# A change to a kernel

A Trainium2 kernel in raw Bass. Each change is traced through the code before it is run; then its result is given, and at the end why.

## The inputs

From the reference program:

~~~python
D_MODEL = 1024
BATCH = 1
SEQ = 256
DEPTH = 2
GRID_W = 64
N_HEADS = 16
N_KV_HEADS = 4
HEAD_DIM = D_MODEL // N_HEADS
GROUP = N_HEADS // N_KV_HEADS
Q_BLOCK = 128
ROPE_THETA = 10000.0
ATTN_QKV = N_HEADS * HEAD_DIM + 2 * N_KV_HEADS * HEAD_DIM
GLA_HEADS = 4
GLA_DK = D_MODEL // 2 // GLA_HEADS
GLA_DV = D_MODEL // GLA_HEADS
GLA_QK = GLA_HEADS * GLA_DK
GLA_V = GLA_HEADS * GLA_DV
GATE_RANK = 16
GATE_TAU = 16.0
GLA_CHUNK = 64
GLA_IN = 2 * GLA_QK + 2 * GLA_V + 2 * GATE_RANK
D_FF = 4 * D_MODEL
N_MIXERS = 2
N_ATTN = (DEPTH + 1) // 2
N_GLA = DEPTH // 2
EPS = 1e-6
N_ATTN_HEADS = 8
ATTN_HEAD_DIM = 64
ATTN_WIDTH = N_ATTN_HEADS * ATTN_HEAD_DIM
MOBA_BLOCK = 256
MOBA_TOPK = 3
Q_CHUNK = 16
CONV_WIDTH = 512
CONV_K = 3
N_BRANCH = 2
SPLIT_SIZES = (ATTN_WIDTH, ATTN_WIDTH, ATTN_WIDTH, CONV_WIDTH, CONV_WIDTH, CONV_WIDTH, D_MODEL, D_MODEL)
IN_COLS = sum(SPLIT_SIZES)
SPLIT_POINTS = tuple(int(s) for s in np.cumsum(SPLIT_SIZES)[:-1])
PEER_HEADS = 8
def setup_inputs(seed=0):
    out = dict(first_inputs(seed))
    for name, value in second_inputs(seed + 1).items():
        if name != "x":
            out[name + "_2"] = value
    return out
def setup_inputs(seed=0):
    import zlib
    import numpy as np
    out = dict(_drawn_inputs(seed))
    spreads = {}
    factors = {'attn_q_norm': 3.731, 'attn_k_norm': 3.43, 'norm2_g_2': 2.878, 'final_g_2': 2.91}
    for name, (base, spread) in spreads.items():
        noise = np.random.default_rng([zlib.crc32(name.encode()), seed]).standard_normal(out[name].shape)
        drawn = base * np.exp(spread * noise) if base else spread * noise
        out[name] = __import__('jax').numpy.asarray(drawn.astype(out[name].dtype))
    for name, factor in factors.items():
        out[name] = (out[name] * factor).astype(out[name].dtype)
    return out
~~~

## The kernel

This version passes the check below. Parts that the changes do not touch are left out, as marked.

~~~python
import math
from contextlib import ExitStack, contextmanager
import numpy as np
import concourse.bass as bass
from concourse import mybir
ALU = mybir.AluOpType
ACT = mybir.ActivationFunctionType
AX = mybir.AxisListType
F32 = mybir.dt.float32
F32R = mybir.dt.float32r
U32 = mybir.dt.uint32
P = 128
D = 1024
S = 256
T = S // P
KC = D // P
HALF = 512
EPS = 1e-6
SLOTS = 4
PANEL = 4096
PIECE = PANEL // 4
PIECES = 3
N_HEADS, N_KV, HD = 16, 4, 64
QK_HEADS = N_HEADS + N_KV
GLA_H, GLA_DK, GLA_DV, CHUNK, RANK = 4, 128, 256, 64, 16
# ... lines 26 to 30 left out
ADA = 6 * D
PH, NKEYS, DKEY, TOPK = 8, 128, 128, 16
EXPERTS = NKEYS * NKEYS
STAGE_SEMS = 150
POOL_SEMS = 200
MASKED = -1e30
GONE = -3.0e38
class Chain:
    def __init__(self, eng, sem):
        self.eng, self.sem, self.n = eng, sem, 0
    def __call__(self, ins):
        self.n += 1
        ins.then_inc(self.sem, 1)
        self.eng.wait_ge(self.sem, self.n)
        return ins
    def several(self, *many):
        for ins in many:
            self.n += 1
            ins.then_inc(self.sem, 1)
        self.eng.wait_ge(self.sem, self.n)
    def clear(self):
        self.eng.sem_clear(self.sem)
# ... lines 53 to 58 left out
class Stage:
    def __init__(self, nc, K, mem, name):
        K.stages += 1
        self.nc, self.K, self.mem, self.name, self.used = nc, K, mem, f"{name}{K.stages}", 0
    def sb(self, name, shape, dt=F32):
        return self.mem.enter_context(self.nc.sbuf_tensor(f"{self.name}_{name}", shape, dt))
    def ps(self, name, shape, dt=F32):
        return self.mem.enter_context(self.nc.psum_tensor(f"{self.name}_{name}", shape, dt))
    def sem(self, name):
        self.used += 1
        return self.mem.enter_context(self.nc.semaphore(f"{self.name}_{name}", num=STAGE_SEMS + self.used - 1))
    def pool_sem(self, name):
        self.K.pool_sems += 1
        return self.mem.enter_context(self.nc.semaphore(f"{self.name}_{name}",
                                                        num=POOL_SEMS + self.K.pool_sems - 1))
# ... lines 74 to 76 left out
def stage(nc, K, name):
    with ExitStack() as mem:
        st = Stage(nc, K, mem, name)
        yield st
        nc.all_engine_barrier(sems_to_clear=range(STAGE_SEMS, STAGE_SEMS + st.used))
def columns(w, n):
    return w[:, n * HALF:(n + 1) * HALF].rearrange("(k p) n -> p k n", p=P)
def ring_view(K, slot, k=KC):
# ... lines 85 to 91 stand in the diff
        if split_done is None:
            assert before < K.used
        elif before >= first:
            dma.wait_ge(split_done, 4 * (before - first) + 4)
        dma.dma_start(ring_view(K, K.loaded % SLOTS, k), src).then_inc(K.ring_in[K.loaded % SLOTS], 16)
# ... lines 97 to 101 left out
def arrived(i):
    return 16 * (i // SLOTS + 1)
class Parts:
    def __init__(self, mem, nc, name, shape):
        self.hi, self.lo = (mem.enter_context(nc.sbuf_tensor(f"{name}_{n}", shape, F32R)) for n in ("hi", "lo"))
def rest_of(dve, out_lo, a, hi):
    return dve.tensor_tensor(out_lo, a, hi.bitcast(F32), ALU.subtract)
def three_passes(pe, out, lhs, rhs, at, to, start, stop, **more):
    pe.matmul(out, at(lhs.hi), to(rhs.hi), start=start, stop=False, **more)
    pe.matmul(out, at(lhs.hi), to(rhs.lo), start=False, stop=False, **more)
    return pe.matmul(out, at(lhs.lo), to(rhs.hi), start=False, stop=stop, **more)
def setup(nc, K, A, first_panels):
    with stage(nc, K, "setup") as st:
        rows = st.sb("rows", [KC, P])
        cols = st.ps("cols", [P, HALF])
        loaded, zeroed, made, turned, gpsimd_own = map(
            st.sem, ("loaded", "zeroed", "made", "turned", "gpsimd_own"))
        with nc.Block(no_gpsimd_drain=True) as block:
            @block.sync
            def _(sp):
                sp.dma_start(K.x[:], A.x[0].rearrange("(t p) d -> p t d", p=P)).then_inc(loaded, 16)
                sp.dma_start(rows[:], A.c_2.rearrange("a (k p) -> (a k) p", p=P)).then_inc(loaded, 16)
                start_panels(sp, K, first_panels)
                sp.wait_ge(loaded, 16 * 2)
# ... lines 126 to 138 left out
            def _(pe):
                pe.wait_ge(loaded, 16 * 2)
                pe.wait_ge(made, 1)
                pe.transpose(cols[:, 0:KC], rows[:], K.ident[0:KC, 0:KC]).then_inc(turned, 1)
            @block.vector
            def _(dve):
                dve.memset(K.layer_base[:], 0.0).then_inc(zeroed, 1)
                dve.wait_ge(turned, 1)
                dve.tensor_copy(K.c_cols[:], cols[:, 0:KC]).then_inc(zeroed, 1)
                dve.wait_ge(zeroed, 2)
def give(pe, K, to, layer, n):
    for b in range(2):
        mm = pe.matmul(to[:, b * HALF:(b + 1) * HALF], K.select[:, n, :],
                       K.ada[:, bass.ds(layer * D + b * HALF, HALF)], start=True, stop=True)
    return mm
class Conditions:
    def __init__(self, st, K, csum, bias, layer):
        self.K, self.csum, self.source, self.layer = K, csum, bias, layer
        self.ps = st.ps("cond", [P, 2, HALF])
        self.bias = st.sb("cond_bias", [6, D])
        self.loaded, self.done = st.sem("cond_loaded"), st.sem("cond_done")
    def sync(self, sp):
        sp.dma_start(self.bias[:], self.source.rearrange("(r n) -> r n", r=6)).then_inc(self.loaded, 16)
    def tensor(self, pe):
        for b in range(2):
            for r in range(6):
                c = r * D + b * HALF
                mm = pe.matmul(self.ps[0:6, b, :], self.K.pick[:, r, :], self.csum[:, c:c + HALF],
                               start=r == 0, stop=r == 5)
        mm.then_inc(self.done, 1)
    def vector(self, dve):
        dve.wait_ge(self.loaded, 16)
# ... lines 171 to 177 stand in the diff
        rows = st.sb("rows", [P, D])
        ssq, ms, std, rstd = (st.sb(n, [P, T]) for n in ("ssq", "ms", "std", "rstd"))
        tp = st.ps("tp", [P, 2 * T, HALF])
        squares = tp[:].rearrange("p (t b) n -> p t (b n)", t=T)
        if modulate is not None:
            given = st.ps("given", [P, 2, D])
        ms_done, std_done, xn_done, turned, hi_done, loaded, stored, given_done, dve_own = map(
            st.sem, ("ms_done", "std_done", "xn_done", "turned", "hi_done", "loaded",
                     "stored", "given_done", "dve_own"))
        def halves(a, n):
            t, h = n // 2, n % 2
            return a[:, 4 * h:4 * h + 4, t * P:(t + 1) * P]
        def bank(n):
            return tp[:, n, :].rearrange("p (k n) -> p k n", k=4)
        with nc.Block(no_gpsimd_drain=True) as block:
            @block.sync
# ... lines 194 to 199 stand in the diff
                    for t in range(T):
                        sp.wait_ge(xn_done, 2 * t + 2)
                        sp.dma_start(out[0][t * P:(t + 1) * P, :], xn[:, t, :]).then_inc(stored, 16)
                    sp.wait_ge(stored, 16 * T)
            @block.scalar
            def _(act):
                act.wait_ge(ms_done, 1)
                act.activation(std[:], ms[:], ACT.Sqrt).then_inc(std_done, 1)
# ... lines 208 to 213 stand in the diff
                own.several(*(dve.tensor_tensor_reduce(squares[:, t, :], K.x[:, t, :], K.x[:, t, :], 1.0, 0.0,
                                                       ALU.mult, ALU.add, ssq[:, t:t + 1]) for t in range(T)))
                dve.tensor_scalar(ms[:], ssq[:], 1.0 / D, EPS, ALU.mult, ALU.add).then_inc(ms_done, 1)
                if modulate is not None:
                    dve.wait_ge(loaded, 16)
                    dve.wait_ge(given_done, 1)
# ... lines 220 to 225 left out
                else:
                    dve.wait_ge(given_done, 2)
# ... lines 228 to 237 left out
                            dve.tensor_tensor(xn[:, t, f:f + HALF], xn[:, t, f:f + HALF],
                                              given[:, 1, f:f + HALF], ALU.add).then_inc(xn_done, 1)
# ... lines 240 to 245 stand in the diff
            def _(pe):
                if modulate is not None:
                    for n in range(2):
# ... lines 249 to 255 stand in the diff
                        f = (4 * h + k) * P
                        mm = pe.transpose(tp[:, n, k * P:(k + 1) * P], xn[:, t, f:f + P], K.ident[:])
                    mm.then_inc(turned, 1)
def split_piece(act, K, w, i, c, piece, piece_free, hi_done):
    if c == 0:
        act.wait_ge(K.ring_in[i % SLOTS], arrived(i))
    if piece >= PIECES:
        act.wait_ge(piece_free, piece - PIECES + 1)
    act.activation(w.hi[:, piece % PIECES, :], K.ring[:, i % SLOTS, c * PIECE:(c + 1) * PIECE],
                   ACT.Copy).then_inc(hi_done, 1)
def chunk_of(K, i, m):
    return ring_view(K, i % SLOTS)[:, :, m * P:(m + 1) * P]
def rest_of_piece(dve, K, w, i, c, piece, hi_done, split_done):
    dve.wait_ge(hi_done, piece + 1)
    rest_of(dve, w.lo[:, piece % PIECES, :], K.ring[:, i % SLOTS, c * PIECE:(c + 1) * PIECE],
            w.hi[:, piece % PIECES, :]).then_inc(split_done, 1)
def project(nc, K, lhs, kinds, evacuate, own_panels=(), following=()):
    panels = take_panels(K, len(kinds))
    with stage(nc, K, "project") as st:
        w = Parts(st.mem, nc, st.name, [P, PIECES, PIECE])
        ps = st.ps("ps", [P, 2, 4, HALF])
        hi_done, split_done, piece_used, bank_free = map(
            st.sem, ("hi_done", "split_done", "piece_used", "bank_free"))
        with nc.Block(no_gpsimd_drain=True) as block:
            @block.sync
            def _(sp):
                start_panels(sp, K, own_panels, split_done, panels[0])
                start_panels(sp, K, following, split_done, panels[0])
            @block.tensor
            def _(pe):
                for n, kind in enumerate(kinds):
                    if n >= 2:
                        pe.wait_ge(bank_free, 2 * (n - 2) + 2)
                    for c in range(4):
                        piece = 4 * n + c
                        pe.wait_ge(split_done, piece + 1)
# ... lines 292 to 321 left out
            def _(dve):
                for n, i in enumerate(panels):
                    for c in range(4):
                        rest_of_piece(dve, K, w, i, c, 4 * n + c, hi_done, split_done)
# ... lines 326 to 328 left out
        side = side_of(st)
# ... lines 330 to 337 left out
        loaded, squared, ms_done, std_done, rotated, turned, moved, dve_own = map(
            st.sem, ("loaded", "squared", "ms_done", "std_done", "rotated", "turned", "moved", "dve_own"))
        with nc.Block(no_gpsimd_drain=True) as block:
            @block.sync
            def _(sp):
                sp.dma_start(gains[:, 0, :], A.attn_q_norm[0:1, :].partition_broadcast(P)).then_inc(loaded, 16)
                sp.dma_start(gains[:, 1, :], A.attn_k_norm[0:1, :].partition_broadcast(P)).then_inc(loaded, 16)
                sp.dma_start(table[:], A.rope_table.rearrange("(t p) a d -> p t a d", p=P)).then_inc(loaded, 16)
            @block.gpsimd
            def _(pool):
                side.gpsimd(pool)
# ... lines 349 to 411 left out
def attend(nc, K, heads, scale, q_of, k_of, v_of, oT, far=None, side_of=None, panels=()):
# ... lines 413 to 421 left out
        scored, bias_done, shift_done, exp_done, normed, turned, moved, pv_done, o_hi, o_moved, dve_own = map(
            st.sem, ("scored", "bias_done", "shift_done", "exp_done", "normed", "turned", "moved",
                     "pv_done", "o_hi", "o_moved", "dve_own"))
        side = side_of(st) if side_of else None
        with nc.Block(no_gpsimd_drain=True) as block:
            @block.sync
            def _(sp):
                if side:
                    side.sync(sp)
                start_panels(sp, K, panels)
            @block.gpsimd
            def _(pool):
                if side:
                    side.gpsimd(pool)
# ... lines 436 to 544 left out
def mlp(nc, K, hT, w_in, w_out, conditions, following=()):
    PAIRS = D_FF // HALF
# ... lines 547 to 549 left out
    panels = take_panels(K, 2 * PAIRS)
# ... lines 551 to 553 left out
    K.loaded = panels[0] + 2 * PAIRS
    csum, ccols, w_ada = conditions
    HALVES = 2 * ADA // HALF
    STEPS = KC // 2
# ... lines 558 to 577 left out
        def by_row(a):
            return a.rearrange("p (k n) -> p k n", k=KC)
# ... lines 580 to 594 left out
            def _(pool):
                def load(n, slot):
                    src = w_ada.rearrange("(a k p) n -> p a k n", a=2, p=P)[:, slot, :, bass.ds(n * HALF, HALF)]
                    pool.dma_start(ada_half[:, slot, :, :], src).then_inc(ada_in[slot], 16)
                for slot in range(2):
                    load(0, slot)
                with pool.Fori(1, HALVES // 2) as j:
                    for slot in range(2):
                        pool.wait_ge(summed, STEPS * (2 * j + (slot - 1)))
                        load(j, slot)
# ... lines 605 to 733 left out
            def _(sp):
                sp.dma_start(wz[:], A.gla_w_in[0][:, z0:z0 + 2 * RANK].rearrange("(k p) n -> p k n", p=P)
                             ).then_inc(loaded, 16)
                sp.wait_ge(cleared, 1)
                for r in range(2):
                    sp.dma_start(up[RANK * r:RANK * (r + 1), r, :], A.gla_w_gate_up[0][r]).then_inc(up_loaded, 16)
                sp.dma_start(up[2 * RANK:2 * RANK + 1, :, :], A.gla_b_gate).then_inc(up_loaded, 16)
# ... lines 741 to 766 left out
            def _(act):
                own = Chain(act, act_own)
                for n in range(4):
                    act.wait_ge(logit_done, n + 1)
                    own(act.activation(size[:, n, :], logit[:, n, :], ACT.Abs))
                for n in range(4):
                    own(act.activation(e[:, n, :], size[:, n, :], ACT.Exp, scale=-1.0))
                for n in range(4):
                    act.activation(ln[:, n, :], e[:, n, :], ACT.Ln, bias=1.0).then_inc(ln_done, 1)
def gla_scan(nc, K, q, k, v, logg, o):
    empty = [(K.loaded + n) % SLOTS for n in range(2)]
    assert K.loaded - K.used <= SLOTS - 2
    with stage(nc, K, "gla_scan") as st:
# ... lines 780 to 789 left out
        wide = st.ps("wide", [P, 8, HALF])
        sums, turn = wide[:, 0:4, :], wide[:, 4:8, :]
        made, decayed, summed, exped, gated, turned, moved, pool_own, dve_own = map(
            st.sem, ("made", "decayed", "summed", "exped", "gated", "turned", "moved", "pool_own", "dve_own"))
# ... lines 794 to 801 left out
        with nc.Block(no_gpsimd_drain=True) as block:
# ... lines 803 to 938 left out
            def _(dve):
# ... lines 940 to 949 left out
                for h in range(GLA_H):
# ... lines 951 to 962 left out
                    for r in range(2):
                        for i, n in enumerate(order[r]):
                            u = 3 * r + i
                            chunk = update(r, i)
                            to = state[:, h % 2, r, i, :]
                            if i == 0:
                                dve.tensor_copy(to, chunk).then_inc(stated, 1)
# ... lines 970 to 974 left out
def gla_out(nc, K, A, o, gate, oT, panels, side_of):
    with stage(nc, K, "gla_out") as st:
        gain = st.sb("gain", [P, GLA_DV])
# ... lines 978 to 980 left out
        side = side_of(st)
        loaded, squared, ms_done, std_done, gated, turned, hi_done, dve_own = map(
            st.sem, ("loaded", "squared", "ms_done", "std_done", "gated", "turned", "hi_done", "dve_own"))
        def halves(a, n):
            t, h = n // 2, n % 2
            return a[:, 4 * h:4 * h + 4, t * P:(t + 1) * P]
        def bank(n):
            return tp[:, n, :].rearrange("p (k n) -> p k n", k=4)
        with nc.Block(no_gpsimd_drain=True) as block:
            @block.sync
            def _(sp):
                sp.dma_start(gain[:], A.gla_out_norm[0:1, :].partition_broadcast(P)).then_inc(loaded, 16)
                side.sync(sp)
                start_panels(sp, K, panels)
            @block.scalar
            def _(act):
                act.activation(squares[:].rearrange("p t (h d) -> p t h d", h=GLA_H), o[:],
                               ACT.Square).then_inc(squared, 1)
                act.wait_ge(ms_done, 1)
                act.activation(std[:], ms[:], ACT.Sqrt).then_inc(std_done, 1)
                for n in range(2 * T):
                    act.wait_ge(turned, n + 1)
                    act.activation(halves(oT.hi, n), bank(n), ACT.Copy).then_inc(hi_done, 1)
            @block.vector
            def _(dve):
# ... lines 1006 to 1021 left out
                for n in range(2 * T):
                    dve.wait_ge(hi_done, n + 1)
# ... lines 1024 to 1026 left out
            def _(pe):
                side.tensor(pe)
                for n in range(2 * T):
                    t, h = n // 2, n % 2
                    pe.wait_ge(gated, t + 1)
                    for k in range(4):
                        f = 4 * h + k
# ... lines 1034 to 1042 stand in the diff
            scaled, factor = (st.sb(n, [P, 2, HALF]) for n in ("scaled", "factor"))
            given = st.ps("given", [P, D])
        hi_done, split_done, piece_used, given_done, factor_done, dve_own = map(
            st.sem, ("hi_done", "split_done", "piece_used", "given_done", "factor_done", "dve_own"))
        with nc.Block(no_gpsimd_drain=True) as block:
            @block.sync
            def _(sp):
                start_panels(sp, K, following, split_done, panels[0])
            @block.tensor
# ... lines 1052 to 1061 stand in the diff
                            for t in range(T):
                                mm = three_passes(pe, ps[:, 2 * n + t, :], lhs, w,
                                                  lambda x: x[:, k, t * P:(t + 1) * P],
                                                  lambda x: x[:, a, kk * HALF:(kk + 1) * HALF],
                                                  start=k == 0, stop=k == KC - 1)
                        mm.then_inc(piece_used, 1)
            @block.scalar
# ... lines 1069 to 1075 stand in the diff
                                       ACT.Copy).then_inc(factor_done, 1)
            @block.vector
            def _(dve):
                own = Chain(dve, dve_own)
                def add(n):
                    dve.wait_ge(piece_used, 4 * n + 4)
                    if scale is not None:
                        dve.wait_ge(factor_done, 1)
# ... lines 1084 to 1096 left out
def block_one(nc, K, A):
    gains = A.norm_mix, A.norm_mlp
    def gain(kind, layer):
        return gains[kind][layer:layer + 1, :]
    def wide(w, panels):
        return [(columns(w, n), KC) for n in panels]
    def pairs(layer, numbers):
        w_in, w_out = A.mlp_w_in[layer], A.mlp_w_out[layer]
# ... lines 1105 to 1112 left out
    with ExitStack() as mem:
        def sb(name, shape):
            return mem.enter_context(nc.sbuf_tensor(name, shape, F32))
        hT = Parts(mem, nc, "attn_hT", [P, KC, S])
        norm(nc, K, gain(0, 0), hT=hT, panels=wide(w_qkv, range(3)) + wide(w_o, range(1)))
# ... lines 1118 to 1120 left out
        project(nc, K, hT, ["tokens"] * 3,
                lambda act, n, t, ps: act.activation(qkv[:, t, n * HALF:(n + 1) * HALF], ps, ACT.Copy),
                following=wide(w_o, range(1, 2)) + pairs(0, range(1)))
# ... lines 1124 to 1130 left out
        residual(nc, K, hT, following=pairs(0, range(1, 2)))
    with ExitStack() as conds:
        csum = conds.enter_context(nc.sbuf_tensor("csum0", [P, ADA], F32))
        with ExitStack() as mem:
            hT = Parts(mem, nc, "mlp0_hT", [P, KC, S])
            norm(nc, K, gain(1, 0), hT=hT)
            mlp(nc, K, hT, A.mlp_w_in[0], A.mlp_w_out[0], conditions(0, csum), following=wide(w_gla, range(SLOTS)))
        with ExitStack() as mem:
            def sb(name, shape):
                return mem.enter_context(nc.sbuf_tensor(name, shape, F32))
# ... lines 1141 to 1161 left out
    with nc.sbuf_tensor("csum1", [P, ADA], F32) as csum:
# ... lines 1163 to 1169 left out
    def __init__(self, st, K):
        self.K = K
        self.whole = st.sb("whole", [P, T, S], mybir.dt.int32)
        self.few = st.sb("few", [P, TOPK], mybir.dt.int32)
        self.own_sem = st.sem("tables_own")
# ... lines 1175 to 1184 left out
class Convolution:
    def __init__(self, st, K, conv_w, b, c, h, hi, lo):
        self.K, self.conv_w, self.b, self.c, self.h, self.hi, self.lo = K, conv_w, b, c, h, hi, lo
        self.rows = st.sb("conv_rows", [CONV_K * 4, P])
        self.w = st.sb("conv_cols", [P, CONV_K, 4])
        self.turned = st.ps("conv_turn", [P, HALF])
        self.z, self.part = (st.sb(n, [P, 4, S]) for n in ("conv_z", "conv_part"))
        self.loaded, self.cols_done, self.cols_moved, self.done, self.hi_done, self.own_sem = map(
            st.sem, ("conv_loaded", "conv_cols_done", "conv_cols_moved", "conv_done", "conv_hi_done",
                     "conv_own"))
    def sync(self, sp):
        sp.dma_start(self.rows[:], self.conv_w).then_inc(self.loaded, 16)
    def tensor(self, pe):
        pe.wait_ge(self.loaded, 16)
        pe.transpose(self.turned[:, 0:12], self.rows[:], self.K.ident[0:12, 0:12]).then_inc(self.cols_done, 1)
    def scalar(self, act):
        act.wait_ge(self.cols_done, 1)
        act.activation(self.w[:].rearrange("p k c -> p (k c)"), self.turned[:, 0:12],
                       ACT.Copy).then_inc(self.cols_moved, 1)
# ... lines 1204 to 1216 left out
    def scalar_end(self, act):
        act.wait_ge(self.done, 1)
        act.activation(self.hi, self.c[:], ACT.Copy).then_inc(self.hi_done, 1)
    def vector(self, dve):
        dve.wait_ge(self.hi_done, 1)
        rest_of(dve, self.lo, self.c[:], self.hi)
def merge(nc, K, y, gates, following):
    panels = take_panels(K, 2)
    with stage(nc, K, "merge") as st:
        w = Parts(st.mem, nc, st.name, [P, PIECES, PIECE])
        wide = st.ps("wide", [P, 2, 4, HALF])
        hi_done, split_done, piece_used, gated, turned, turned_hi, dve_own = map(
            st.sem, ("hi_done", "split_done", "piece_used", "gated", "turned", "turned_hi", "dve_own"))
        def halves(a, n):
            t, h = n // 2, n % 2
            return a[:, 4 * h:4 * h + 4, t * P:(t + 1) * P]
        def bank(n):
            return wide[:, 0, n, :].rearrange("p (k n) -> p k n", k=4)
        with nc.Block(no_gpsimd_drain=True) as block:
            @block.sync
            def _(sp):
                start_panels(sp, K, following, split_done, panels[0])
            @block.tensor
            def _(pe):
                for a in range(2):
                    for k in range(4):
                        piece = 4 * a + k
                        pe.wait_ge(split_done, piece + 1)
# ... lines 1245 to 1251 left out
                for n in range(2 * T):
# ... lines 1253 to 1257 left out
                    mm.then_inc(turned, 1)
            @block.vector
            def _(dve):
# ... lines 1261 to 1275 left out
                for n in range(2 * T):
                    dve.wait_ge(turned_hi, n + 1)
                    rest_of(dve, halves(y.lo, n), bank(n), halves(y.hi, n))
            @block.scalar
            def _(act):
                for a, i in enumerate(panels):
                    for c in range(4):
                        split_piece(act, K, w, i, c, 4 * a + c, piece_used, hi_done)
# ... lines 1284 to 1304 stand in the diff
        value = st.sb("value", [P, 2, TOPK])
        place = st.sb("place", [P, 2, TOPK], U32)
# ... lines 1307 to 1310 left out
        half = st.sb("half", [P, 2, TOPK], U32)
# ... lines 1312 to 1315 left out
        at_u, at_v = (st.sb(n, [P, T, TOPK], U32) for n in ("at_u", "at_v"))
        shift, total, inverse = (st.sb(n, [P, T]) for n in ("shift", "total", "inverse"))
# ... lines 1318 to 1352 stand in the diff
                    pool.indirect_dma_start(
                        u_row(j), None, rows_u,
                        bass.IndirectOffsetOnAxis(ap=at_u[:, t, j:j + 1], axis=0)).then_inc(u_in[j], 16)
                def gather_v(t, j):
                    pool.indirect_dma_start(
                        v_slot[:, j % VS, :], None, rows_v,
                        bass.IndirectOffsetOnAxis(ap=at_v[:, t, j:j + 1], axis=0)).then_inc(v_in[j % VS], 16)
                def unit(n, t, last, start=0, start_u=0):
                    pool.wait_ge(at_v_ready, n + 1)
                    if not last:
                        pool.wait_ge(at_u_ready, n + 2)
# ... lines 1364 to 1379 left out
                pool.wait_ge(at_u_ready, 1)
                pool.wait_ge(at_v_ready, 1)
                for j in range(TOPK):
                    if j == TOPK - 4:
                        pool.wait_ge(at_u_ready, 2)
                        for i in range(SECOND):
# ... lines 1386 to 1392 stand in the diff
                unit(0, 0, False, start=VS, start_u=SECOND)
                with pool.Fori(0, PH - 1) as h:
                    for t in (1, 0):
                        unit(2 * h + 2 - t, t, False)
                unit(M - 1, 1, True)
            @block.vector
            def _(dve):
# ... lines 1400 to 1408 left out
                def choose(head, t):
# ... lines 1410 to 1432 left out
                    dve.tensor_scalar(at_u[:, t, :], expert_f[:], K.layer_base[:, 0:1], None,
                                      ALU.add).then_inc(at_u_ready, 1)
                def keep_for_v(n, t):
                    dve.wait_ge(v_used, 16 * n + AHEAD)
                    dve.wait_ge(at_u_ready, n + 2)
                    dve.tensor_copy(at_v[:, t, :], at_u[:, t, :]).then_inc(at_v_ready, 1)
                def dot(n, t, j):
                    dve.wait_ge(u_in[j], l * U_LAYER + 16 * n + 16)
                    dve.tensor_tensor_reduce(u_row(j), u_row(j), h2_ps[:, t, :], 1.0, 0.0, ALU.mult, ALU.add,
                                             dots[:, t, j:j + 1]).then_inc(dots_done, 1)
                def unit(n, t, head=None, start=0, last=False):
                    if head is not None:
                        choose(head, 1 - t)
                    for j in range(start, TOPK):
                        dot(n, t, j)
# ... lines 1448 to 1450 left out
                    dve.wait_ge(gelu_done, n + 1)
                    dve.tensor_tensor(weight[:, t, :], gelu[:, t, :], gate[:, t, :],
# ... lines 1453 to 1475 stand in the diff
                        for t in (1, 0):
                            unit(2 * h + 2 - t, t, head=h + 1)
                unit(M - 1, 1, last=True)
# ... lines 1479 to 1481 left out
                n, also = M - 1, u_row(0)
                dve.wait_ge(dots_done, M * TOPK)
                dve.wait_ge(weight_done, M)
                for i, j in enumerate(BY_DVE):
# ... lines 1486 to 1493 left out
                    if i == 4:
                        dve.wait_ge(v_used, 16 * (M - 1) + AHEAD)
                        dve.wait_ge(factor_done, 1)
# ... lines 1497 to 1499 left out
                dve.wait_ge(v_used, 16 * (M - 1) + by_pe(TOPK) + AHEAD)
                own(dve.tensor_tensor(also, also, y[:, 1, :, :].rearrange("p b n -> p (b n)"), ALU.add))
# ... lines 1502 to 1543 stand in the diff
                                   accum_out=total[:, t:t + 1]).then_inc(e_done, 1)
                def unit(n, t, last):
                    if not last:
# ... lines 1547 to 1551 left out
                    for j in range(TOPK):
                        if last and j in BY_DVE:
                            continue
                        act.activation(diagonal[t][:, j, :], K.ident[:], ACT.Copy,
                                       scale=weight[:, t, j:j + 1]).then_inc(diagonal_ready, 1)
                gates(0, 0)
                with act.Fori(0, PH - 1) as h:
                    for t in range(T):
                        unit(2 * h + t, t, False)
                unit(2 * PH - 2, 0, False)
                unit(2 * PH - 1, 1, True)
                act.wait_ge(given_done, 1)
                act.activation(factor, given, ACT.Copy).then_inc(factor_done, 1)
# ... lines 1565 to 1590 stand in the diff
                for c in range(2):
                    score(c)
                for c in range(2, M + 1):
                    if c < M:
# ... lines 1595 to 1597 left out
                pe.wait_ge(scores_moved, M)
# ... lines 1599 to 1602 left out
                def unit(n, t, last=False):
# ... lines 1604 to 1617 left out
                pe.wait_ge(dots_done, TOPK * (M - 1))
                give(pe, K, given, l, g2).then_inc(given_done, 1)
                unit(M - 1, 1, last=True)
def block_two(nc, K, A):
    with nc.Fori(0, LAYERS) as l:
        begin_ring(nc, K)
        def layer(w):
            return w[bass.ds(l, 1)]
        def matrix(w):
            return layer(w).rearrange("a k n -> (a k) n")
        SHIFT1, SCALE1, GATE1, SHIFT2, SCALE2, GATE2 = range(6)
        def wide(w, panels):
# ... lines 1630 to 1639 stand in the diff
                turned = {n: sb(f"mix_{n}", [P, 4, S]) for n in ("q", "k", "b", "c", "h")}
                v = sb("mix_v", [P, T, HALF])
                gates = sb("mix_gates", [P, 2, T, D])
                kinds = ["q", "k", "v", "b", "c", "h", 0, 1, 2, 3]
                def evacuate(act, n, half, ps):
# ... lines 1645 to 1651 left out
                project(nc, K, hT, ["features" if k in turned else "tokens" for k in kinds], evacuate,
                        own_panels=wide(w_in, range(SLOTS, len(kinds))),
                        following=[(w, 4) for w in proj] + wide(w_out, range(2)))
                def head(a):
                    return lambda h: turned[a][h % 2 * HD:h % 2 * HD + HD, h // 2, :]
                conv_w = layer(A.conv_w_2).rearrange("a k (c p) -> (a k c) p", p=P)
                attend(nc, K, MH, HD ** -0.5, head("q"), head("k"),
                       lambda h, k: v[:, k, h * HD:(h + 1) * HD], hT, far=K.far,
                       side_of=lambda st: Convolution(st, K, conv_w, turned["b"], turned["c"], turned["h"],
# ... lines 1661 to 1672 stand in the diff
    with ExitStack() as kept:
        def sb(name, shape, dt=F32):
            return kept.enter_context(nc.sbuf_tensor(name, shape, dt))
        K.ring = sb("ring", [P, SLOTS, PANEL])
        K.x = sb("x", [P, T, D])
        K.ident = sb("ident", [P, P])
        K.pick = sb("pick", [P, 6, 6])
        K.select = sb("select", [6, 6, P])
        K.ada = sb("ada", [6, LAYERS * D])
        K.c_cols = sb("c_cols", [P, KC])
        K.layer_base = sb("layer_base", [P, 1])
        K.far = sb("far", [P, T, S])
# ... lines 1685 to 1690 stand in the diff
        norm(nc, K, A.final_g_2.rearrange("(a n) -> a n", a=1), out=out)
_INS = ["x", "norm_mix", "norm_mlp", "attn_w_qkv", "attn_q_norm", "attn_k_norm", "attn_w_o", "gla_w_in",
        "gla_w_gate_up", "gla_b_gate", "gla_out_norm", "gla_w_o", "mlp_w_in", "mlp_w_out", "final_norm",
        "c_2", "norm1_g_2", "norm2_g_2", "w_ada_2", "b_ada_2", "w_in_2", "conv_w_2", "w_attn_proj_2",
        "w_conv_proj_2", "w_out_2", "w_query_2", "sub_keys_2", "expert_u_2", "expert_v_2", "final_g_2"]
def rope_table():
    half = HD // 2
# ... lines 1698 to 1703 left out
def kernel(**inputs):
# ... lines 1705 to 1709 left out
    A = Kept()
# ... lines 1711 to 1721 left out
~~~

## The check

Each version is built for the chip and then run in the instruction-level simulator with its race detector on. The run must end, and the outputs must be finite and agree with the reference within bounds. A version can fail by a data race, a semaphore race, a deadlock, NaN or inf, wrong values, a read of memory that it has not written, or a refusal by the build. The simulator fills memory that was never written with NaN and refuses most reads of bytes that still belong to an earlier tile.

## Change 1, to the kernel above

~~~diff
--- before.py
+++ after.py
@@ -85,7 +85,7 @@
     return K.ring[:, slot, :].rearrange("p (k n) -> p k n", k=k)
 def begin_ring(nc, K):
     K.loaded = K.used = 0
-    nc.all_engine_barrier(sems_to_clear=range(K.ring_in[0].num, K.ring_in[-1].num + 1))
+    nc.all_engine_barrier(sems_to_clear=range(K.ring_in[0].num, K.keys_in.num + 1))
 def start_panels(dma, K, panels, split_done=None, first=None):
     for src, k in panels:
         before = K.loaded - SLOTS
@@ -171,7 +171,8 @@
         dve.wait_ge(self.done, 1)
         dve.tensor_tensor(self.K.ada[:, self.layer * D:(self.layer + 1) * D],
                           self.ps[0:6, :, :].rearrange("p b n -> p (b n)"), self.bias[:], ALU.add)
-def norm(nc, K, gain, modulate=None, hT=None, out=None, keep=None, panels=(), side_of=None):
+def norm(nc, K, gain, modulate=None, hT=None, out=None, keep=None, panels=(), side_of=None, whole=None,
+         load=()):
     with stage(nc, K, "norm") as st:
         xn = st.sb("xn", [P, T, D]) if keep is None else keep
         side = side_of(st) if side_of else None
@@ -194,6 +195,8 @@
             def _(sp):
                 sp.dma_start(rows[:], gain.partition_broadcast(P)).then_inc(loaded, 16)
                 start_panels(sp, K, panels)
+                for to, source in load:
+                    sp.dma_start(to, source).then_inc(K.keys_in, 16)
                 if side:
                     side.sync(sp)
                 if out is not None:
@@ -208,6 +211,9 @@
                 for n in range(2 * T if hT else 0):
                     act.wait_ge(turned, n + 1)
                     act.activation(halves(hT.hi, n), bank(n), ACT.Copy).then_inc(hi_done, 1)
+                for n in range(0, 2 * T if whole is not None else 0, 2):
+                    act.wait_ge(turned, n + 1)
+                    act.activation(halves(whole, n), bank(n), ACT.Copy)
             @block.vector
             def _(dve):
                 own = Chain(dve, dve_own)
@@ -240,6 +246,9 @@
                 for n in range(2 * T if hT else 0):
                     dve.wait_ge(hi_done, n + 1)
                     rest_of(dve, halves(hT.lo, n), bank(n), halves(hT.hi, n))
+                for n in range(1, 2 * T if whole is not None else 0, 2):
+                    dve.wait_ge(turned, n + 1)
+                    dve.tensor_copy(halves(whole, n), bank(n))
                 if side:
                     side.vector(dve)
             @block.tensor
@@ -249,7 +258,7 @@
                         give(pe, K, given[:, n, :], modulate[0], modulate[1 + n]).then_inc(given_done, 1)
                 if side:
                     side.tensor(pe)
-                for n in range(2 * T if hT else 0):
+                for n in range(2 * T if hT or whole is not None else 0):
                     t, h = n // 2, n % 2
                     pe.wait_ge(xn_done, n + 1)
                     for k in range(4):
@@ -1034,9 +1043,26 @@
                         mm = pe.transpose(tp[:, n, k * P:(k + 1) * P], o[:, t, f // 2, f % 2 * P:(f % 2 + 1) * P],
                                           K.ident[:])
                     mm.then_inc(turned, 1)
-def residual(nc, K, lhs, scale=None, following=()):
+class Keys:
+    def __init__(self, st, K, keys, keysT):
+        self.K, self.keys, self.keysT = K, keys, keysT
+        self.ps = st.ps("keys_ps", [P, 2, 4, P])
+        self.turned, self.moved = st.sem("keys_turned"), st.sem("keys_moved")
+    def tensor(self, pe, n):
+        if n == 0:
+            pe.wait_ge(self.K.keys_in, 16 * 2)
+        if n >= 2:
+            pe.wait_ge(self.moved, n - 1)
+        for m in range(4):
+            mm = pe.transpose(self.ps[:, n % 2, m, :], self.keys[:, 4 * n + m, :], self.K.ident[:])
+        mm.then_inc(self.turned, 1)
+    def scalar(self, act, n):
+        act.wait_ge(self.turned, n + 1)
+        act.activation(self.keysT[:, 4 * n:4 * n + 4, :], self.ps[:, n % 2, :, :], ACT.Copy).then_inc(self.moved, 1)
+def residual(nc, K, lhs, scale=None, following=(), side_of=None):
     panels = take_panels(K, 2)
     with stage(nc, K, "residual") as st:
+        side = side_of(st) if side_of else None
         w = Parts(st.mem, nc, st.name, [P, PIECES, PIECE])
         ps = st.ps("ps", [P, 4, HALF])
         if scale is not None:
@@ -1052,10 +1078,14 @@
             def _(pe):
                 if scale is not None:
                     give(pe, K, given, *scale).then_inc(given_done, 1)
+                for n in range(2 if side else 0):
+                    side.tensor(pe, n)
                 for n in range(2):
                     for c in range(4):
                         piece = 4 * n + c
                         a = piece % PIECES
+                        if side and piece in (2, 3):
+                            side.tensor(pe, piece)
                         pe.wait_ge(split_done, piece + 1)
                         for kk in range(2):
                             k = 2 * c + kk
@@ -1069,7 +1099,12 @@
             def _(act):
                 for n, i in enumerate(panels):
                     for c in range(4):
+                        if n == 0 and c == 3 and side:
+                            for m in range(2):
+                                side.scalar(act, m)
                         split_piece(act, K, w, i, c, 4 * n + c, piece_used, hi_done)
+                    for m in (2, 3) if n == 0 and side else ():
+                        side.scalar(act, m)
                     if n == 0 and scale is not None:
                         act.wait_ge(given_done, 1)
                         act.activation(factor[:].rearrange("p b n -> p (b n)"), given[:],
@@ -1284,21 +1319,19 @@
                 for n in range(2 * T):
                     act.wait_ge(turned, n + 1)
                     act.activation(halves(y.hi, n), bank(n), ACT.Copy).then_inc(turned_hi, 1)
-def peer(nc, K, A, l, h2, h2T, sub_keys, g2):
+def peer(nc, K, A, l, h2, h2T, keysT, g2):
     VS = 8
     U_LAYER = 16 * 2 * PH
     V_LAYER = U_LAYER * TOPK // VS
     AHEAD = 24
     rows_u = A.expert_u_2.rearrange("l e d -> (l e) d")
     rows_v = A.expert_v_2.rearrange("l e d -> (l e) d")
-    EARLY = {8: (0, 1), 9: (2, 3), 10: (4, 5), 11: (6, 7), 12: (8, 9), 13: (10, 11)}
     BY_DVE = range(1, TOPK, 2)
     M = 2 * PH
     panels = take_panels(K, SLOTS)
     def u_row(j):
         return K.ring[:, panels[j // 4] % SLOTS, j % 4 * D:(j % 4 + 1) * D]
     with stage(nc, K, "peer") as st:
-        w = Parts(st.mem, nc, st.name, [P, PIECES, PIECE])
         scores = st.sb("scores", [P, T, PH, 2 * NKEYS])
         v_slot = st.sb("v_slot", [P, VS, D])
         now, rest = (st.sb(n, [P, 2 * NKEYS]) for n in ("now", "rest"))
@@ -1318,35 +1351,23 @@
         e, gate, dots, gelu, weight = (st.sb(n, [P, T, TOPK]) for n in ("e", "gate", "dots", "gelu", "weight"))
         diagonal = [st.sb(f"diagonal{t}", [P, TOPK, P]) for t in range(T)]
         scaled, factor = h2, u_row(1)
-        keys = diagonal[0][:]
-        keysT = diagonal[1][:, 0:2, :]
         q = diagonal[1][:, 4:8, :].rearrange("p (s t) n -> p s t n", s=2)
         h2_ps = st.ps("h2_ps", [P, T, D])
         y = st.ps("y", [P, T, 2, HALF])
-        q_ps, scores_ps = y[:, 0, :, :], y[:, 1, :, :]
-        keys_ps = y[:, 0, :, S:S + P]
+        queries = h2_ps[:, 1, :].rearrange("p (b n) -> p b n", b=2)
+        q_ps, scores_ps = queries[:, :, 0:S], queries[:, :, S:2 * S]
         given = h2_ps[:, 0, :]
         u_in = [st.pool_sem(f"u_in{j}") for j in range(TOPK)]
         v_in = [st.pool_sem(f"v_in{j}") for j in range(VS)]
-        (keys_in, hi_done, split_done, q_done, q_moved, keys_moved, scored, scores_moved,
-         h2_there, given_done, factor_done) = map(
-            st.sem, ("keys_in", "hi_done", "split_done", "q_done", "q_moved", "keys_moved",
-                     "scored", "scores_moved", "h2_there", "given_done", "factor_done"))
+        q_done, q_moved, scored, scores_moved, h2_there, given_done, factor_done = map(
+            st.sem, ("q_done", "q_moved", "scored", "scores_moved", "h2_there", "given_done", "factor_done"))
         (at_u_ready, at_v_ready, dots_done, shift_done, e_done, gelu_done, weight_done,
          diagonal_ready, v_used, v_by_dve, paced, dve_own) = map(
             st.sem, ("at_u_ready", "at_v_ready", "dots_done", "shift_done", "e_done",
                      "gelu_done", "weight_done", "diagonal_ready", "v_used", "v_by_dve", "paced", "dve_own"))
-        def by_row(a):
-            return a.rearrange("p (k n) -> p k n", k=KC)
         def by_pe(rows):
             return rows - len([j for j in BY_DVE if j < rows])
         with nc.Block() as block:
-            @block.sync
-            def _(sp):
-                for half_m in range(2):
-                    m = slice(half_m * PH, (half_m + 1) * PH)
-                    sp.dma_start(keys[:, m, :], sub_keys[half_m * 4:half_m * 4 + 4].rearrange(
-                        "h a n d -> n (h a) d")).then_inc(keys_in, 16)
             @block.gpsimd
             def _(pool):
                 def gather_u(n, t, j):
@@ -1386,7 +1407,7 @@
                             pool.wait_ge(dots_done, i + 1)
                             gather_u(1, 1, i)
                     if j % 4 == 0:
-                        pool.wait_ge(split_done, j + 4)
+                        pool.wait_ge(q_done, j + 4)
                     gather_u(0, 0, j)
                     if j < VS:
                         gather_v(0, j)
@@ -1453,23 +1474,15 @@
                                       ALU.mult).then_inc(weight_done, 1)
                     if not last:
                         keep_for_v(n, 1 - t)
-                for c in range(M):
-                    dve.wait_ge(hi_done, c + 1)
-                    a = c % PIECES
-                    rest_of(dve, by_row(w.lo[:, a, :]), chunk_of(K, panels[c // 4], c % 4),
-                            by_row(w.hi[:, a, :])).then_inc(split_done, 1)
-                    if c == 4:
-                        dve.wait_ge(scores_moved, 2)
-                        choose(0, 0)
-                        dve.wait_ge(at_u_ready, 1)
-                        dve.tensor_copy(at_v[:, 0, :], at_u[:, 0, :]).then_inc(at_v_ready, 1)
-                    if c == 7:
-                        choose(0, 1)
-                        dve.wait_ge(h2_there, 2 * T)
-                    for j in EARLY.get(c, ()):
-                        dot(0, 0, j)
+                dve.wait_ge(scores_moved, 2)
+                choose(0, 0)
+                dve.wait_ge(at_u_ready, 1)
+                dve.tensor_copy(at_v[:, 0, :], at_u[:, 0, :]).then_inc(at_v_ready, 1)
+                choose(0, 1)
+                dve.wait_ge(h2_there, 2)
+                unit(0, 0)
                 dve.wait_ge(scores_moved, M)
-                unit(0, 0, start=sum(map(len, EARLY.values())))
+                dve.wait_ge(h2_there, 2 * T)
                 own.clear()
                 with dve.Fori(0, PH - 1) as h:
                     with own.turn():
@@ -1502,42 +1515,33 @@
                 give_x(1, also)
             @block.scalar
             def _(act):
-                def split(c):
-                    if c % 4 == 0:
-                        act.wait_ge(K.ring_in[panels[c // 4] % SLOTS], arrived(panels[c // 4]))
-                    if c >= PIECES:
-                        act.wait_ge(q_done, c - PIECES + 1)
-                    act.activation(by_row(w.hi[:, c % PIECES, :]), chunk_of(K, panels[c // 4], c % 4),
-                                   ACT.Copy).then_inc(hi_done, 1)
                 def move_queries(c):
                     act.wait_ge(q_done, c + 1)
-                    act.activation(q[:, c % 2, :, :], q_ps[:, c % 2, 0:S].rearrange("p (t n) -> p t n", t=T),
+                    if c >= 2:
+                        act.wait_ge(scored, c - 1)
+                    act.activation(q[:, c % 2, :, :], q_ps[:, c % 2, :].rearrange("p (t n) -> p t n", t=T),
                                    ACT.Copy).then_inc(q_moved, 1)
-                    act.activation(keysT[:, c % 2, :], keys_ps[:, c % 2, :], ACT.Copy).then_inc(keys_moved, 1)
                 def move_scores(c):
                     act.wait_ge(scored, c + 1)
                     a = c % 2 * NKEYS
                     act.activation(scores[:, :, c // 2, a:a + NKEYS],
-                                   scores_ps[:, c % 2, 0:S].rearrange("p (t n) -> p t n", t=T),
+                                   scores_ps[:, c % 2, :].rearrange("p (t n) -> p t n", t=T),
                                    ACT.Copy).then_inc(scores_moved, 1)
-                for c in range(3):
-                    split(c)
-                for t in range(T):
+                def copy_h2(t):
                     for f in (0, HALF):
                         act.activation(h2_ps[:, t, f:f + HALF], h2[:, t, f:f + HALF], ACT.Copy).then_inc(h2_there, 1)
+                copy_h2(0)
                 for c in range(2):
                     move_queries(c)
-                split(3)
                 for c in range(2):
                     move_scores(c)
-                for c in range(4, M + 3):
+                for c in range(2, M + 1):
                     if c < M:
-                        split(c)
-                    if c >= 5:
-                        move_scores(c - 3)
-                    if c < M + 2:
-                        move_queries(c - 2)
+                        move_queries(c)
+                    if c >= 3:
+                        move_scores(c - 1)
                 act.wait_ge(scored, M)
+                copy_h2(1)
                 def gates(n, t):
                     act.wait_ge(shift_done, n + 1)
                     act.activation(e[:, t, :], best[:, t, :], ACT.Exp, bias=shift[:, t:t + 1],
@@ -1565,26 +1569,22 @@
             @block.tensor
             def _(pe):
                 pe.sem_inc(v_used, AHEAD)
-                pe.wait_ge(keys_in, 32)
                 def project_chunk(c):
+                    if c % 4 == 0:
+                        pe.wait_ge(K.ring_in[panels[c // 4] % SLOTS], arrived(panels[c // 4]))
                     if c >= 2:
                         pe.wait_ge(q_moved, c - 1)
-                        pe.wait_ge(keys_moved, c - 1)
-                    pe.transpose(keys_ps[:, c % 2, :], keys[:, c, :], K.ident[:])
-                    pe.wait_ge(split_done, c + 1)
                     for k in range(KC):
-                        mm = three_passes(pe, q_ps[:, c % 2, 0:S], w, h2T,
-                                          lambda x: x[:, c % PIECES, k * P:(k + 1) * P], lambda x: x[:, k, :],
-                                          start=k == 0, stop=k == KC - 1)
+                        mm = pe.matmul(q_ps[:, c % 2, :], chunk_of(K, panels[c // 4], c % 4)[:, k, :], h2T[:, k, :],
+                                       start=k == 0, stop=k == KC - 1)
                     mm.then_inc(q_done, 1)
                 def score(c):
                     pe.wait_ge(q_moved, c + 1)
-                    pe.wait_ge(keys_moved, c + 1)
                     if c >= 2:
                         pe.wait_ge(scores_moved, c - 1)
                     for t in range(T):
                         mm = pe.matmul(scores_ps[:, c % 2, t * P:(t + 1) * P], q[:, c % 2, t, :],
-                                       keysT[:, c % 2, :], start=True, stop=True)
+                                       keysT[:, c, :], start=True, stop=True)
                     mm.then_inc(scored, 1)
                 for c in range(2):
                     project_chunk(c)
@@ -1630,10 +1630,16 @@
             return [(columns(w, n), KC) for n in panels]
         w_in, w_out, w_query = (matrix(w) for w in (A.w_in_2, A.w_out_2, A.w_query_2))
         proj = [matrix(w).rearrange("(k p) n -> p k n", p=P) for w in (A.w_attn_proj_2, A.w_conv_proj_2)]
+        layer_mem = ExitStack()
+        keysT = layer_mem.enter_context(nc.sbuf_tensor("keysT", [P, 2 * PH, P], F32))
         with ExitStack() as mem:
+            keys = mem.enter_context(nc.sbuf_tensor("keys", [P, 2 * PH, P], F32))
+            sub_keys = layer(A.sub_keys_2).rearrange("l h a n d -> (l h) a n d")
             hT = Parts(mem, nc, "mix_hT", [P, KC, S])
             norm(nc, K, layer(A.norm1_g_2), modulate=(l, SCALE1, SHIFT1), hT=hT,
-                 panels=wide(w_in, range(SLOTS)))
+                 panels=wide(w_in, range(SLOTS)),
+                 load=[(keys[:, half * PH:(half + 1) * PH, :],
+                        sub_keys[half * 4:half * 4 + 4].rearrange("h a n d -> n (h a) d")) for half in range(2)])
             with ExitStack() as inner:
                 def sb(name, shape):
                     return inner.enter_context(nc.sbuf_tensor(name, shape, F32))
@@ -1661,12 +1667,12 @@
                                                       hT.hi[:, 4:8, :], hT.lo[:, 4:8, :]))
                 merge(nc, K, hT, gates, following=wide(w_query, range(2)))
             residual(nc, K, hT, scale=(l, GATE1),
-                     following=wide(w_query, range(2, 4)))
-        with ExitStack() as mem:
+                     following=wide(w_query, range(2, 4)), side_of=lambda st: Keys(st, K, keys, keysT))
+        with layer_mem as mem:
             h2 = mem.enter_context(nc.sbuf_tensor("h2", [P, T, D], F32))
-            h2T = Parts(mem, nc, "h2T", [P, KC, S])
-            norm(nc, K, layer(A.norm2_g_2), modulate=(l, SCALE2, SHIFT2), hT=h2T, keep=h2)
-            peer(nc, K, A, l, h2, h2T, layer(A.sub_keys_2).rearrange("l h a n d -> (l h) a n d"), GATE2)
+            h2T = mem.enter_context(nc.sbuf_tensor("h2T", [P, KC, S], F32))
+            norm(nc, K, layer(A.norm2_g_2), modulate=(l, SCALE2, SHIFT2), whole=h2T, keep=h2)
+            peer(nc, K, A, l, h2, h2T, keysT, GATE2)
 def program(nc, A, out):
     K = Kept()
     K.stages = K.pool_sems = 0
@@ -1685,6 +1691,7 @@
         K.places = sb("places", [P, TOPK])
         K.zeros = sb("zeros", [P, HALF])
         K.ring_in = [kept.enter_context(nc.semaphore(f"ring_in{n}")) for n in range(SLOTS)]
+        K.keys_in = kept.enter_context(nc.semaphore("keys_in"))
         block_one(nc, K, A)
         block_two(nc, K, A)
         begin_ring(nc, K)
~~~

### Trace

1. The diff, hunk by hunk.
 - `begin_ring` clears up to `K.keys_in.num`.
 - `norm` gains `whole` (one F32 transposed copy: even banks by ACT, odd by DVE) and `load` (DMAs raising `K.keys_in`).
 - `Keys` is new: PSUM `keys_ps` [P,2,4,P], semaphores `turned` and `moved`. `residual` runs it through `side_of`.
 - `peer` drops the split `w`, the sync block, `keys`, `keys_in`, `hi_done`, `split_done` and `keys_moved`. `q_ps` and `scores_ps` move from `y` into `h2_ps[:, 1, :]`.
 - The pool waits on `q_done` instead of `split_done`. The DVE prologue becomes a plain `unit(0, 0)`. ACT copies `h2` in two parts. PE multiplies plain F32.
 - `block_two` allocates `keysT` in `layer_mem`, `keys` in `mem`, and one F32 `h2T`.
 - `program` allocates `K.keys_in` right after the ring semaphores.

2. `keys_in` count. Two DMAs of 16 per layer; `pe.wait_ge(self.K.keys_in, 16 * 2)` needs both. No partial fill can reach 32. `begin_ring(nc, K)` at the top of each trip clears it behind a barrier, after the previous trip's residual waited for it. If the numbers are allocated consecutively, the range holds only five semaphores. `keys` stays live until `mem` closes, after the residual. This closes.

3. `norm` with `whole`. T = 2, so n = 0..3. PE transposes into `tp[:, n, :]`, one bank each. ACT takes n = 0, 2 after `turned` 1, 3; DVE takes n = 1, 3 after `turned` 2, 4. At any time PE writes only a later bank. `halves(whole, n)` covers four disjoint quarters, so `h2T` is fully written before `peer`, with the stage barrier between them. PE's range condition now admits `whole`. Sound.

4. `Keys` in `residual`: deadlock? PE does side 0 and 1, then pieces 0 and 1, then side 2 (`moved` >= 1), piece 2, side 3 (`moved` >= 2), piece 3. ACT splits pieces 0, 1, 2 without a wait because PIECES = 3, then moves 0 and 1, splits piece 3 (`piece_used` >= 1, met by piece 0), then moves 2 and 3. Every wait has an earlier source. Each half of `keys_ps` is 4*128*4 = 2048 bytes, one bank; PE rewrites half 0 only after `moved` 1. PSUM sum: 2 + 4 + 2 (`given`) = 8 banks. It fits.

5. SBUF. `keys` and `keysT` are 16*128*4 = 8 KiB each. `peer` loses 24 KiB of `w` and half of `h2T` while gaining `keysT`. The mixer gains 16 KiB; the `attend` buffers are left out, so its total cannot be formed.

6. `peer` operands. The ring chunk is F32 and `h2T` is F32; `chunk_of(...)[:, k, :]` is [128,128] as stationary and `h2T[:, k, :]` is [128,256] as moving, so the output is 256 columns of one bank. `keysT[:, c, :]` was written in `residual`. Legal. PE waits on `ring_in` for each panel at c = 0, 4, 8, 12, replacing ACT's removed wait.

7. Pool against PE on the ring. For j = 0, `q_done` >= 4 says chunks 0..3, all of panel 0, have been read; for j = 12, `q_done` >= 16. `u_row(j)` lies in panel j // 4. Closed by `pool.wait_ge(q_done, j + 4)`.

8. DVE order. `choose(0, 0)` needs `scores_moved` 2 and `choose(0, 1)` follows. `unit(0, 0)` reads `h2_ps[:, 0, :]` after `h2_there` 2. Its wait on `gelu_done` 1 needs ACT to get past `scored` M and `gates(0, 0)`; PE's scores do not depend on DVE, so there is no cycle. The second half of `h2_ps` is awaited with `h2_there` 4 before the loop reads it. ACT's `copy_h2(1)` comes after `scored` M and its own last score move.

9. The new PSUM places. `h2_ps` is [P,2,1024] F32: 8 KiB, four banks, call them 0..3. `h2_ps[:, 1, :]` is banks 2 and 3, and `queries` gives one bank per b. `q_ps[:, b]` is columns 0..255 and `scores_ps[:, b]` columns 256..511 of that same bank. So the queries and scores of one parity share a bank. Earlier the queries sat in `y[:, 0]` and the scores in `y[:, 1]`, in different banks. Does anything now keep PE's query writes away from ACT's score reads?

10. First trips. PE: project 0 (bank 2), project 1 (bank 3), score 0 (bank 2, after `q_moved` 1), score 1 (bank 3, after `q_moved` 2). ACT then does `move_scores(0)`, reading bank 2 after `scored` 1. PE goes on to project 2, which writes bank 2. Its only non-ring wait is `pe.wait_ge(q_moved, c - 1)` = 1, long satisfied. Nothing requires `scores_moved` 1. Here timing might separate the two, since score 1 lies between.

11. Middle trip, c = 4. The lines inside the loop at 1595 to 1597 are left out; they are untouched by the diff, and the printed frame pairs project c with a score of an earlier chunk. ACT's `move_scores(c - 1)` for c >= 3 and its wait `scored` >= c - 1 fit score(c - 1). PE at c = 3: project 3 (bank 3), then score 2 (bank 2, after `q_moved` 3), raising `scored` to 3. At c = 4: project 4 waits for `q_moved` >= 3, already true, and also for panel 1, which ordinarily arrived long ago. It starts writing bank 2 columns 0..255 at once, for eight matmuls. ACT, having done `move_queries(3)` once `q_done` is 4, runs `act.wait_ge(scored, 3)` and reads bank 2 columns 256..511. Both are released by the end of score 2, so they overlap in practice.

12. Is it a conflict although the columns are disjoint? The Trainium skill's PSUM page says two engines on the same bank and quadrant at once raise a collision, disjoint columns included. Both accesses span all 128 partitions. The wait `scores_moved` >= c - 1 stands only in `score(c)`, after the project; `project_chunk(c)` has none. A write of bank c % 2 by project c is therefore unordered with the read by `move_scores(c - 2)`. The pattern repeats up to c = 15.

13. Could `start=True` in the shared bank also spoil values? Project c's accumulation ends before score c starts, and each score matmul has `start=True, stop=True`, a group of its own, so no open group is cleared. Values would be right if the collision were ignored. The `q` slots are guarded by `act.wait_ge(scored, c - 1)`.

14. Weighing. Side work, semaphores, ring reuse and SBUF lifetimes hold as far as printed. The remaining fault is the PE write against the ACT read in one bank, unordered from c = 2 on and practically simultaneous from c = 4. The forecast is a PSUM bank conflict in `peer` between `project_chunk` and `move_scores`. The doubt is that the deciding loop lines are left out.

Verdict before the run: it fails with a data race (chance of passing: 20 in 100).

### Result

The version failed with a data race.

~~~text
PsumBankConflict: PSUM bank conflict (core 0): PE WRITE(peer24_h2_ps) and the earlier Activation READ(peer24_h2_ps) both use PSUM bank 2, partitions 0-31, and nothing orders them: the earlier instruction is Activation instruction #584 and engine PE is only synchronized with Activation instructions through #583.
Prior Instruction I-7902 : ACT Activation wait:S[peer24_scored]>=1 out=[dt.float32@peer24_scores_set:[[4096, 128], [2048, 2], [1, 128]]] in=[dt.float32@peer24_h2_ps_set+1280:[[2048, 128], [1, 256]], 0, 1, 0] func=ActivationFunctionType.Copy  update:S[peer24_scores_moved]++1
Current Instruction I-8114 :  PE Matmult wait:S[peer24_q_moved]>=1 out=[dt.float32@peer24_h2_ps_set+1024:[[2048, 128], [1, 256]]] in=[dt.float32@h2T_set:[[2048, 128], [1, 256]], dt.float32@ring_set+8448:[[16384, 128], [1, 128]]] start_tensor_calc=True stop_tensor_calc=False tile_size=(128, 128) tile_position=(0, 0) 
~~~

## Trying a fix

Steps 9 to 12 found it. The ACT read at `+1280`, awaiting `scored` >= 1, is `move_scores(0)`; the PE write at `+1024`, awaiting `q_moved` >= 1, is project 2, both in bank 2. `project_chunk` must wait for `scores_moved` itself; this keeps the new PSUM layout.

~~~diff
--- before.py
+++ after.py
@@ -1575,4 +1575,5 @@
                     if c >= 2:
                         pe.wait_ge(q_moved, c - 1)
+                        pe.wait_ge(scores_moved, c - 1)
                     for k in range(KC):
                         mm = pe.matmul(q_ps[:, c % 2, :], chunk_of(K, panels[c // 4], c % 4)[:, k, :], h2T[:, k, :],
~~~

`scores_moved` >= c - 1 counts `move_scores(c - 2)`, the last reader of the bank that project c writes. ACT reaches that move after `move_queries(c - 1)`, which needs project c - 1, and after score c - 2; neither needs project c, if the left-out PE loop pairs project c with score c - 1 as it likely does. Bytes and semaphores stay the same. The main doubt is a later fault that this one hid, in the gathers or the DVE prologue. Chance of passing: 83 in 100.

The patched version failed with a data race.

~~~text
RaceCondition: Single-core race (core 0)
WRITE(peer24_h2_ps) without proper synchronization with prior op READ(peer24_h2_ps) which is Activation instruction #612, but this WRITE is only synchronized with Activation instructions through #611.
Prior Instruction I-7972 : ACT Activation wait:S[peer24_scored]>=15 out=[dt.float32@peer24_scores_set+1792:[[4096, 128], [2048, 2], [1, 128]]] in=[dt.float32@peer24_h2_ps_set+1280:[[2048, 128], [1, 256]], 0, 1, 0] func=ActivationFunctionType.Copy  update:S[peer24_scores_moved]++1
Current Instruction I-7976 : ACT Activation wait:S[peer24_scored]>=16 out=[dt.float32@peer24_h2_ps_set+1024:[[2048, 128], [1, 512]]] in=[dt.float32@h2_set+1024:[[2048, 128], [1, 512]], 0, 1, 0] func=ActivationFunctionType.Copy  update:S[peer24_h2_there]++1
~~~

### A second try, on top of the first

The first fault is gone and another that it hid now shows. Both instructions are ACT's. The read at `+1280`, awaiting `scored` >= 15, is `move_scores(14)`, instruction #612; the write at `+1024`, 512 columns, is the first copy of `copy_h2(1)` and covers the read's columns 256..511 of bank 2. Its wait `scored` M = 16 shows PE's progress; PE last waited for `scores_moved` 14, so ACT is covered only through #611. Issue order on ACT proves no completion. The change set this off by putting the scores into `h2_ps[:, 1, :]`; the second copy has the same gap against `move_scores(15)`. A repair must wait for ACT's own reads: `scores_moved` >= M before `copy_h2(1)` covers both banks.

~~~diff
--- before.py
+++ after.py
@@ -1542,4 +1542,5 @@
                         move_scores(c - 1)
                 act.wait_ge(scored, M)
+                act.wait_ge(scores_moved, M)
                 copy_h2(1)
                 def gates(n, t):
~~~

`scores_moved` reaches M = 16 when all of ACT's score moves are complete, including 14 and 15, so neither copy can overwrite unread scores. All sixteen moves are issued before the wait and need only PE, whose waits they satisfy; no cycle arises. The queries were read before and are covered by `scored`. Space is unchanged. What remains is some unseen ordering gap in the left-out part of `choose`, `unit` or the gathers, now run in a new order. Chance of passing: 80 in 100.

The patched version passed the check.

The patched version passed and was not run on a chip. The first wait cures the PE fault and gives up the overlap of project c with `move_scores(c - 2)`, which the shared bank forbids. The second orders ACT's reads before its copies. The first forecast guessed at the left-out PE loop. It also errs at c = 3: `move_scores(1)` comes before `move_queries(2)` on ACT, not after it, and there is still no cycle. The second cause gives the wrong reason in "so ACT is covered only through #611": `scores_moved` 14 shows only `move_scores(13)`, which is #610. #611 is `move_queries(15)`, which `score(15)` awaits by `q_moved` 16.

## Why change 1 failed

The rule for the first fault is that of the Trainium skill's PSUM page: two engines may not be in one bank and quadrant at once, even at disjoint columns. On a chip an overlap raises the collision error and mostly corrupts the read; whether these two overlap there is not run. Before the change the same order was safe: queries lay in `y[:, 0]` and scores in `y[:, 1]`, each with its own reuse wait.

The second fault stays inside ACT. The check wants an earlier read complete before a later write of its bytes, within ACT too, and a wait on a semaphore raised by the read, or by a later compute instruction of its engine, or an explicit drain, has to show it. Before the change the copies wrote `h2_ps` while the scores were read from `y`, so no bytes were shared. The old order `act.wait_ge(scored, M)` tells of PE's matmuls, and of ACT only what PE had itself awaited. Whether a chip would let this copy overtake the read is not shown.

The trace in hindsight. The forecast was right about the first fault. Steps 9 to 12 decided it: a shared bank, and no `scores_moved` wait before `project_chunk`. The result settles the doubt of step 10 for the checker: it objects at c = 2, whatever the timing, because it asks for an order.

Step 8 missed the second fault. It placed `copy_h2(1)` after ACT's "own last score move" and took issue order for completion. Step 14 is therefore too wide in naming one remaining fault.

Step 4 is false in "splits pieces 0, 1, 2 without a wait": `split_piece` waits for `K.ring_in` at c = 0, and only the `piece_free` wait is absent. Its conclusion stands.

Step 11 inferred the loop order from left-out lines and guessed that panel 1 "ordinarily arrived long ago"; the fault at c = 2 needs no such guess. It is also loose in giving `scored` >= c - 1 beside `move_scores(c - 1)`: that wait belongs to `move_queries(c)`, and `move_scores(c - 1)` waits for `scored` >= c. Step 5 left the mixer's space open; the patched version passed, which settles it.

To carry over. When a change moves two PSUM regions into one bank, list every pair of engines on that bank and quadrant and check that waits order their accesses, reads included, and not only those to the same columns. A guard placed before one function's write does not cover another write issued ahead of it. Check one engine's own reads against its later writes of the same bytes as well: issue order is not completion.
